# A change to a kernel

A Trainium2 kernel in raw Bass. Each change is traced through the code before it is run; then its result is given, and at the end why.

## The inputs

From the reference program:

~~~python
D_MODEL = 1024
BATCH = 1
SEQ = 1024
DEPTH = 1
DEC_BATCH = 8
DEC_SEQ = 4
PAST_LEN = 2048
PAGE_SIZE = 128
N_HEADS = 8
QK_NOPE = 64
QK_ROPE = 32
V_HEAD = 64
Q_RANK = 384
KV_RANK = 256
CONV_CH = 512
CONV_WIDTH = 31
D_ATT = N_HEADS * V_HEAD
D_MIX = D_ATT + CONV_CH
D_IN = Q_RANK + KV_RANK + QK_ROPE + 2 * CONV_CH
D_FF = 2816
PLE_DIM = 256
ROPE_BASE = 10000.0
EPS = 1e-6
Q_BLOCK = 128
SCALE = (QK_NOPE + QK_ROPE) ** -0.5
NEG_INF = -1e30
kernel_name = 'hymba_mla_conformer_macaron_ple_step'
~~~

The reference program's inputs, by name, type and shape:

~~~text
x_prompt: float32 [1, 1024, 1024]
x_sample: float32 [8, 4, 1024]
cache_ckv: float32 [1, 160, 128, 256]
cache_kpe: float32 [1, 160, 128, 32]
state_conv: float32 [1, 8, 30, 512]
page_table: int32 [8, 16]
p_prompt: float32 [1, 1, 1024, 256]
p_sample: float32 [1, 8, 4, 256]
g_ff1: float32 [1, 1024]
w1_gate: float32 [1, 1024, 2816]
w1_up: float32 [1, 1024, 2816]
w1_down: float32 [1, 2816, 1024]
g_mix: float32 [1, 1024]
w_in: float32 [1, 1024, 1696]
g_q: float32 [1, 384]
w_q_up: float32 [1, 384, 8, 96]
g_kv: float32 [1, 256]
w_uk: float32 [1, 256, 8, 64]
w_uv: float32 [1, 256, 8, 64]
conv_w: float32 [1, 31, 512]
conv_b: float32 [1, 512]
g_cn: float32 [1, 512]
b_cn: float32 [1, 512]
w_o: float32 [1, 1024, 1024]
g_ff2: float32 [1, 1024]
w2_gate: float32 [1, 1024, 2816]
w2_up: float32 [1, 1024, 2816]
w2_down: float32 [1, 2816, 1024]
g_ple: float32 [1, 1024]
w_pg: float32 [1, 1024, 1024]
b_pg: float32 [1, 1024]
w_pp: float32 [1, 256, 1024]
g_final: float32 [1024]
~~~

## The kernel

This version passes the check below. Parts that the changes do not touch are left out, as marked.

~~~python
from contextlib import ExitStack
import concourse.bass as bass
from concourse import mybir
P = 128
D_MODEL, SEQ, DEC_B, DEC_T = 1024, 1024, 8, 4
ROWS = SEQ + DEC_B * DEC_T
NRB = 3
RB = ROWS // NRB
KC = D_MODEL // P
D_FF = 2816
GROUPS = D_FF // (2 * P)
Q_RANK, KV_RANK, ROPE, NOPE, VH = 384, 256, 32, 64, 64
QC, VC = Q_RANK // P, KV_RANK // P
HEADS = 8
PAIRS = HEADS // 2
CONV_CH, TAPS = 512, 31
CC = CONV_CH // P
HIST = TAPS - 1
PAGE, N_PAGES = 128, 16
PAST = PAGE * N_PAGES
TH = HEADS * DEC_T
NEW = DEC_B * DEC_T
QB = SEQ // P
SCALE = (NOPE + ROPE) ** -0.5
EPS = 1e-6
RAW = 2
RING = 6
FFN_SLOTS = GROUPS * 6
WIN_TILES = 14
N_FF1 = 0
N_WIN = N_FF1 + FFN_SLOTS
N_WO = N_WIN + WIN_TILES
N_FF2 = N_WO + KC
N_PLE = N_FF2 + FFN_SLOTS
PLE_ORDER = ["pp0", "g0", "p0", "p1", "p2", "g1", "g2", "g3", "pp1", "g4", "g5", "g6", "g7"]
PLE_RING = {"pp0": 4, "g0": 5, "g1": 0, "g2": 1, "g3": 2, "pp1": 3, "g4": 5, "g5": 0, "g6": 1, "g7": 2}
N_ALL = N_PLE + len(PLE_ORDER)
FF2_RING = N_FF2 % RING
G_FF1, G_MIX, G_FF2, G_PLE, G_FIN = (KC * i for i in range(5))
G_Q = 5 * KC
G_KV = G_Q + QC
G_CN = G_KV + VC
B_CN = G_CN + CC
B_CONV = B_CN + CC
B_PG = B_CONV + CC
W_CONV = B_PG + KC
N_GAINS = W_CONV + CC * TAPS
PW_PE = 0
PW_NOPE = PW_PE + QC * 2 * ROPE
PW_UK = PW_NOPE + QC * P
PW_UV = PW_UK + VC * P
PW_UKT = PW_UV + VC * P
PW = PW_UKT + 2 * KV_RANK
DOWN = NRB * KC
T_FF1 = 0
T_WIN = T_FF1 + 6 * GROUPS
T_FF2 = T_WIN + CC * NRB
T_PLE = T_FF2 + 6 * GROUPS
Y_NORM1 = 0
Y_FF1 = Y_NORM1 + NRB
Y_WIN = Y_FF1 + DOWN * GROUPS + 2
WIN_SINGLES = ([(0, 0), (1, 0), (2, 0), "sum", (3, 0)] + [(j, r) for r in (1, 2) for j in range(4)]
               + [(j, r) for j in (4, 5) for r in range(NRB)])
Y_LAT = Y_WIN + len(WIN_SINGLES)
Y_LN = Y_LAT + 2 * NRB
Y_WO = Y_LN + 2 * NRB
WO_ORDER = ([(o, r) for o in (0, 1) for r in range(NRB)] + [(o, 0) for o in range(2, 8)]
# ... lines 68 to 70 left out
Y_PLE = Y_FF2 + DOWN * GROUPS + NRB
PLE_TILES = [(4 * half + i, r) for half in range(2) for r in range(NRB) for i in range(4)]
C96 = 3
K96 = (KV_RANK + ROPE) // C96
TOK = 256
TILES = PAST // TOK
LAST = 2 * TILES - 1
PPT = TOK // PAGE
LAT = KV_RANK + ROPE
BUFS = 4
LOOP_TAPS = QB
Z_PROJ = 12
class Tally:
    def __init__(self, eng, sem):
        self.eng, self.sem, self.n, self.off = eng, sem, 0, 0
    def hit(self, ins):
        ins.then_inc(self.sem, 1)
        self.n += 1
    def sync(self):
        self.eng.wait_ge(self.sem, self.off + self.n)
def program(nc, wstream, pairw, xT, hist, gains, trig, ident_d, tri_d, smask_d, cache,
            wuv_d, ptab_d, yT, ckvT, kpeT, convp, convs):
    f32, f32r, i32 = mybir.dt.float32, mybir.dt.float32r, mybir.dt.int32
    ALU, ACT, AX = mybir.AluOpType, mybir.ActivationFunctionType, mybir.AxisListType
    ctx = ExitStack()
    def scope():
        return ExitStack()
    def sb(st, name, shape, dt=f32):
        return st.enter_context(nc.sbuf_tensor(name, shape, dt))
    ident = sb(ctx, "ident", [P, P])
    ones = sb(ctx, "ones", [P, P])
    gain = sb(ctx, "gain", [P, N_GAINS])
# ... lines 103 to 120 left out
    SS = sb(zs, "SS", [P, 2, TOK + NEW])
# ... lines 122 to 129 left out
    sqs = sb(zb, "sqs", [P, QC, RB])
    vext = sb(zb, "vext", [P, CC, HIST + SEQ])
    vs = sb(zb, "vs", [P, CC, DEC_B, HIST + DEC_T])
# ... lines 133 to 157 left out
    V = sb(zc, "V", [P, QB, P])
# ... lines 159 to 174 left out
    PT = sb(zo, "PT", [P, 2, 2, SEQ])
    sb(zo, "pad_o2", [P, CC * ROWS - 4 * SEQ + CC * ROWS])
    cacc = sb(zo, "cacc", [P, CC, ROWS])
    zo.close()
    zb.close()
    ps = ctx.enter_context(nc.psum_tensor("ps", [P, 8, 512], f32))
    psf = ps[:, :, :].rearrange("p b n -> p (b n)")
    def sem(name):
        return ctx.enter_context(nc.semaphore(name))
    x_in = [sem(f"x_in{r}") for r in range(NRB)]
    const_in = sem("const_in")
    hist_in = sem("hist_in")
    raw_in = [sem(f"raw_in{i}") for i in range(RAW)]
    ready0 = sem("ready0")
# ... lines 189 to 197 left out
    n32_ready, n_high, n_ready = sem("n32_ready"), sem("n_high"), sem("n_ready")
# ... lines 199 to 210 left out
        sem(n) for n in ("ln_red", "ln_cent", "ln_sq", "ln_root", "ln_scaled", "ln_act", "ln_hi", "ln_lo"))
    c_in = [sem(f"c_in{i}") for i in range(BUFS)]
    c_used = sem("c_used")
    wuv_in = sem("wuv_in")
    lt_ready, lt_done = sem("lt_ready"), sem("lt_done")
    ss_ready, ss_max, ss_exp = sem("ss_ready"), sem("ss_max"), sem("ss_exp")
    pt_ready, pt_done = sem("pt_ready"), sem("pt_done")
    acc_done, olat_ready = sem("acc_done"), sem("olat_ready")
    ot_ready, ot_done = sem("ot_ready"), sem("ot_done")
    out_state = sem("out_state")
    dve_step, act_step = sem("dve_step"), sem("act_step")
    def rows(r):
        return slice(r * RB, (r + 1) * RB)
    def kap(i):
        return i if i < 4 else 4 + 2 * (i - 4)
    def load_tile(eng, n, seqs):
        if n >= BUFS:
            eng.wait_ge(c_used, n - BUFS + 1)
        grp, c = divmod(n, TILES)
        for j in seqs:
            for pg in range(PPT):
                at = (4 * grp + j) * N_PAGES + PPT * c + pg
                page = eng.value_load(ptab[0:1, at:at + 1], min_val=0, max_val=cache.shape[0] - 1)
                eng.dma_start(ctile[n % BUFS][:, j, pg, :], cache[page]).then_inc(c_in[n % BUFS], 16)
    block = ctx.enter_context(nc.Block())
    @block.sync
    def _(sp):
        for r in range(NRB):
            sp.dma_start(h[:, :, rows(r)], xT[:, :, rows(r)]).then_inc(x_in[r], 16)
            if r == 0:
                for s in range(RAW):
                    sp.dma_start(raw[s][:, :], wstream[s]).then_inc(raw_in[s], 16)
                sp.dma_start(gain[:, :], gains).then_inc(const_in, 16)
        sp.dma_start(ident[:, :], ident_d).then_inc(const_in, 16)
        sp.dma_start(tri[:, :], tri_d).then_inc(const_in, 16)
        sp.dma_start(smask[:, :, :], smask_d).then_inc(const_in, 16)
        sp.dma_start(ptab[:, :], ptab_d).then_inc(const_in, 16)
        with sp.Fori(0, (N_WO - RAW) // RAW) as g:
            for s in range(RAW):
# ... lines 250 to 254 left out
        with sp.Fori(1, PAIRS) as p:
            sp.wait_ge(proj_ready, Z_PROJ * p)
            sp.dma_start(pw[:, :], pairw[p]).then_inc(pw_in, 16)
        sp.wait_ge(const_in, 5 * 16)
        sp.wait_ge(proj_ready, Z_PROJ * PAIRS)
        load_tile(sp, 0, (0, 1, 2, 3))
        sp.wait_ge(rope_done, PAIRS)
        load_tile(sp, 1, (0, 1, 2, 3))
        sp.dma_start(wuv[:, :, :], wuv_d).then_inc(wuv_in, 16)
        sp.wait_ge(av_ready, PAIRS * QB)
        for n in range(2, LAST + 1):
            load_tile(sp, n, (0, 1, 2))
        sp.wait_ge(c_used, LAST + 1)
        for s in range(RAW):
            sp.dma_start(raw[(N_WO + s) % RAW][:, :], wstream[N_WO + s]).then_inc(raw_in[(N_WO + s) % RAW], 16)
# ... lines 270 to 278 left out
    def _(pool):
        nc.gpsimd.memset(ones[:, :], 1.0).then_inc(ready0, 1)
        nc.gpsimd.memset(stat[:, 23:24], EPS).then_inc(ready0, 1)
        nc.gpsimd.memset(stat[:, 16:17], 0.0).then_inc(pair_free, 2)
        nc.gpsimd.memset(stat[:, 17:18], 0.0).then_inc(one_free, 4)
        nc.gpsimd.memset(stat[:, 18:19], 0.0).then_inc(proj_free, 4)
        nc.gpsimd.memset(stat[:, 19:20], 0.0).then_inc(s_free, 2)
        nc.gpsimd.memset(stat[:, 20:21], 0.0).then_inc(t4_done, 1)
        nc.gpsimd.memset(stat[:, 21:22], 0.0).then_inc(t5_done, 1)
        nc.gpsimd.memset(stat[:, 22:23], 0.0).then_inc(av_lo, 2)
        pool.wait_ge(n_ready, 2 * NRB)
        nc.gpsimd.memset(vext[:, :, 0:HIST], 0.0).then_inc(ready0, 1)
        for c in range(CC):
            pool.dma_start(vs[:, c, :, 0:HIST], hist[:, c]).then_inc(hist_in, 16)
        pool.wait_ge(lat_norm, 2 * NRB)
        pool.dma_start(ckvT, ckv[:, :, :]).then_inc(out_state, 16)
        pool.wait_ge(kpe_ready, 1)
        pool.dma_start(kpeT, kpe[:, :]).then_inc(out_state, 16)
        pool.wait_ge(hist_in, 16 * CC)
        pool.wait_ge(pair_free, 2 + T_FF2)
        pool.dma_start(convp, vext[:, :, SEQ:SEQ + HIST]).then_inc(out_state, 16)
        for c in range(CC):
            pool.dma_start(convs[:, c], vs[:, c, :, DEC_T:DEC_T + HIST]).then_inc(out_state, 16)
        for r in range(NRB):
            pool.wait_ge(n32_ready, 4 * NRB + r + 1)
            pool.dma_start(yT[:, :, rows(r)], n32[:, :, :]).then_inc(y_out, 16)
        pool.wait_ge(y_out, 16 * NRB)
        pool.wait_ge(out_state, 16 * (3 + CC))
    @block.tensor
    def _(pe):
        def split_product(out, w_h, w_l, x_h, x_l, first, last):
            nc.tensor.matmul(out, w_l, x_h, start=first, stop=False)
            nc.tensor.matmul(out, w_h, x_l, start=False, stop=False)
            return nc.tensor.matmul(out, w_h, x_h, start=False, stop=last)
        def contract(out, ring, r, chunks=KC, src=(n_hi, n_lo), cols=0):
            for c in range(chunks):
                w = slice(cols + c * P, cols + (c + 1) * P)
                last = split_product(out, whi[ring][:, w], wlo[ring][:, w], src[0][:, c, rows(r)],
                                     src[1][:, c, rows(r)], c == 0, c == chunks - 1)
            return last
        def row_sum(y, wait_sem, wait_val, src):
            pe.wait_ge(wait_sem, wait_val)
            pe.wait_ge(one_free, y + 1)
            nc.tensor.matmul(ps[:, 4 + y % 4, 0:RB], ones[:, :], src, start=True, stop=True).then_inc(one_ready, 1)
        def norm_sum(norm, r, y):
            row_sum(y, sq_summed, NRB * norm + r + 1, red[:, :])
        def ffn(n0, t0, y0, norm, ring0):
            t0h = t0 - (CC * NRB if t0 else 0)
            def body(g, first, last):
                def hidden(t):
                    r, f = divmod(t, 2)
                    pe.wait_ge(w_split, 6 * g + (n0 + 2 * f + 1))
                    pe.wait_ge(n_ready, NRB * norm + r + 1)
                    pe.wait_ge(pair_free, 6 * g + (t0 + t + 1))
                    b = 2 * ((t0 + t) % 2)
                    contract(ps[:, b, 0:RB], (ring0 + 2 * f) % RING, r)
                    pe.wait_ge(w_split, 6 * g + (n0 + 2 * f + 2))
                    contract(ps[:, b + 1, 0:RB], (ring0 + 2 * f + 1) % RING, r).then_inc(pair_ready, 1)
                def down_part(o, r, f, y):
                    s = (ring0 + 4 + f) % RING
                    w = slice(o * P, (o + 1) * P)
                    return split_product(ps[:, 4 + y % 4, 0:RB], whi[s][:, w], wlo[s][:, w],
                                         hid_hi[:, f, rows(r)], hid_lo[:, f, rows(r)], f == 0, f == 1)
# ... lines 342 to 378 left out
            body(GROUPS - 1, False, True)
        pe.wait_ge(ready0, 2)
        norm_sum(0, 0, Y_NORM1)
        norm_sum(0, 1, Y_NORM1 + 1)
# ... lines 383 to 394 left out
        for c in range(CC):
            for r in range(NRB):
# ... lines 397 to 403 left out
                if 0 <= x < 2 * NRB:
                    row_sum(y, lat_red, x + 1, sqs[:, 0, :])
                    y += 1
        pe.wait_ge(const_in, 5 * 16)
        with pe.Fori(0, PAIRS) as p:
            pe.wait_ge(pw_in, 16 * p + 16)
            def proj(z, m, n, kc, col, width, rhs, col0=0):
                out = ps[0:m, 4 + z % 4, col0:col0 + n]
                for c in range(kc):
                    last = nc.tensor.matmul(out, pw[:, col + c * width:col + (c + 1) * width], rhs(c),
                                            start=(c == 0), stop=(c == kc - 1))
                return last
            for z in range(3):
                if z == 2:
                    pe.wait_ge(av_lo, QB * p + 2)
                pe.wait_ge(proj_free, Z_PROJ * p + (z + 1))
                proj(z, 2 * ROPE, RB, QC, PW_PE, 2 * ROPE, lambda c: cq[:, c, rows(z)]).then_inc(proj_ready, 1)
# ... lines 421 to 447 left out
            def scores(i):
                for hh in range(2):
                    pe.wait_ge(s_free, 2 * QB * p + (2 * i + hh + 1))
                    w = (i + 1) * P
                    for c in range(0, w, 512):
                        e = min(w, c + 512)
                        last = nc.tensor.matmul(psf[:, hh * 1024 + c:hh * 1024 + e], q[:, hh, i * P:(i + 1) * P],
                                                k[:, hh, c:e], start=True, stop=True)
                    last.then_inc(s_ready, 1)
            def transposes(i):
                for hh in range(2):
                    pe.wait_ge(p_norm, 2 * QB * p + (2 * i + hh + 1))
                    for c in range(0, i + 1, 4):
                        if i < 4:
# ... lines 462 to 464 left out
                        ready, done = ((t4_ready, t4_done), (t5_ready, t5_done))[bank - 4]
                        pe.wait_ge(done, 12 * p + (idx + 1))
                        for j in range(c, min(i + 1, c + 4)):
                            last = nc.tensor.transpose(ps[:, bank, (j - c) * P:(j - c + 1) * P],
                                                       pr[:, i % 2, hh, j * P:(j + 1) * P], ident[:, :])
                        last.then_inc(ready, 1)
            def values(i):
                pe.wait_ge(t4_done, 12 * p + (1 + kap(i + 1)))
                pe.wait_ge(t5_done, 12 * p + (1 + kap(i + 1)))
                pe.wait_ge(av_lo, QB * p + (i + 1))
                for j in range(i + 1):
                    for hh in range(2):
                        last = nc.tensor.matmul(ps[VH * hh:VH * (hh + 1), 6 + i % 2, 0:P],
                                                V[:, j, VH * hh:VH * (hh + 1)], PT[:, i % 2, hh, j * P:(j + 1) * P],
                                                start=(j == 0), stop=(j == i))
                last.then_inc(av_ready, 1)
# ... lines 481 to 488 left out
        def latents_T(n, j):
            x = 4 * n + j
            if x >= 2:
                pe.wait_ge(lt_done, x - 1)
            for pg in range(PPT):
                for c in range(C96):
                    last = nc.tensor.transpose(ps[0:K96, 2 * (x % 2) + pg, c * P:(c + 1) * P],
                                               ctile[n % BUFS][:, j, pg, c * K96:(c + 1) * K96], ident[:, :])
            last.then_inc(lt_ready, 1)
# ... lines 498 to 516 left out
        def sample_probs_T(n):
            pe.wait_ge(ss_exp, n + 1)
            if n:
                pe.wait_ge(pt_done, n)
            for pg in range(PPT):
                last = nc.tensor.transpose(ps[:, 6, pg * P:(pg + 1) * P], SS[:, n % 2, pg * P:(pg + 1) * P],
                                           ident[:, :])
            if n % TILES == TILES - 1:
                last = nc.tensor.transpose(ps[0:NEW, 6, TOK:TOK + P], SS[:, n % 2, TOK:TOK + NEW], ident[:, :])
            last.then_inc(pt_ready, 1)
# ... lines 527 to 544 left out
        def outputs_T(grp):
            pe.wait_ge(olat_ready, grp + 1)
            pe.wait_ge(ot_done, grp + 1)
            for c in range(VC):
                last = nc.tensor.transpose(ps[:, 7, KV_RANK + c * P:KV_RANK + (c + 1) * P], olat[:, c * P:(c + 1) * P],
                                           ident[:, :])
            last.then_inc(ot_ready, 1)
# ... lines 552 to 618 left out
    def _(act):
        step = Tally(act, act_step)
        def high(n, ring, idx=None, add=0):
            act.wait_ge(raw_in[n % RAW], 16 * (n // RAW + 1) + 8 * add)
            nc.scalar.activation(whi[ring][:, :], raw[n % RAW][:, :], ACT.Copy).then_inc(w_hi, 1)
        def squares(norm, r, sem_, val, src=h, dst=sq, ready=sq_ready, summed=sq_summed):
            act.wait_ge(sem_, val)
            kk = NRB * norm + r
            if kk:
                act.wait_ge(summed, kk)
            nc.scalar.activation(dst[:, :, :], src[:, :, rows(r)], ACT.Square).then_inc(ready, 1)
        def norm_high(norm, r):
            act.wait_ge(n32_ready, NRB * norm + r + 1)
            nc.scalar.activation(n_hi[:, :, rows(r)], n32[:, :, :], ACT.Copy).then_inc(n_high, 1)
        def norm_root(norm, r, y, then_high=True):
            act.wait_ge(one_ready, y + 1)
            if norm == 4 and r:
                act.wait_ge(n32_ready, NRB * norm + r)
            nc.scalar.activation(rstd[:, :], ps[:, 4 + y % 4, 0:RB], ACT.Sqrt, scale=1.0 / D_MODEL,
                                 bias=stat[:, 23:24]).then_inc(root, 1)
            if norm < 4 and then_high:
                norm_high(norm, r)
        def ffn(n0, t0, y0, norm, ring0, nexts):
            def body(g, first, last):
                def hidden(t):
                    r, f = divmod(t, 2)
                    act.wait_ge(pair_ready, 6 * g + (t0 + t + 1))
                    act.wait_ge(pair_free, 6 * g + (t0 + t + 1))
                    nc.scalar.activation(gact[:, t % 2, :], ps[:, 2 * ((t0 + t) % 2), 0:RB], ACT.Silu)\
                        .then_inc(act_gate, 1)
                    act.wait_ge(pair_free, 6 * g + (t0 + t + 3))
                    nc.scalar.activation(hid_hi[:, f, rows(r)], prod[:, t % 2, :], ACT.Copy).then_inc(hid_high, 1)
                def next_high(i):
                    if not last:
                        high(n0 + 6 + i, (ring0 + i) % RING, add=6 * g)
                    elif i < len(nexts):
                        high(*nexts[i])
# ... lines 656 to 685 left out
            body(GROUPS - 1, False, True)
        act.wait_ge(ready0, 2)
        high(N_FF1, 0)
        high(N_FF1 + 1, 1)
# ... lines 690 to 700 left out
        def lat_squares(m, r):
            n_src, c = ((cq, QC), (ckv, VC))[m]
            act.wait_ge(one_free, 4 + Y_WIN + WIN_SINGLES.index((4, 2)) + 1)
            if NRB * m + r:
                act.wait_ge(lat_norm, NRB * m + r)
            nc.scalar.activation(sqs[:, 0:c, :], n_src[:, :, rows(r)], ACT.Square).then_inc(lat_sq, 1)
        def gate(c, r):
            t = T_WIN + c * NRB + r
            act.wait_ge(pair_ready, t + 1)
            b = 2 * (t % 2) + 1
            if r < NRB - 1:
                nc.scalar.activation(vext[:, c, HIST + r * RB:HIST + (r + 1) * RB], ps[:, b, 0:RB], ACT.Sigmoid)\
                    .then_inc(act_gate, 1)
            else:
                nc.scalar.activation(vext[:, c, HIST + r * RB:HIST + SEQ], ps[:, b, 0:SEQ - r * RB], ACT.Sigmoid)
                nc.scalar.activation(vs[:, c, :, HIST:HIST + DEC_T],
                                     ps[:, b, SEQ - r * RB:RB].rearrange("p (b t) -> p b t", b=DEC_B), ACT.Sigmoid)\
                    .then_inc(act_gate, 1)
        def lat_root_(x):
            m, r = divmod(x, NRB)
            y = Y_LAT + x
            act.wait_ge(one_ready, y + 1)
            nc.scalar.activation(sqs[:, 1, :], ps[:, 4 + y % 4, 0:RB], ACT.Sqrt, scale=1.0 / (P * (QC, VC)[m]),
                                 bias=stat[:, 23:24]).then_inc(lat_root, 1)
# ... lines 725 to 738 left out
        with act.Fori(0, PAIRS) as p:
            def evac(z, dsts):
                act.wait_ge(proj_ready, Z_PROJ * p + (z + 1))
                for d, s in dsts:
                    last = nc.scalar.activation(d, s, ACT.Copy)
                last.then_inc(proj_free, 1)
# ... lines 745 to 759 left out
            def untile(i):
                for x in range(1 if i < 4 else 2):
                    act.wait_ge(t4_ready, 12 * p + (kap(i) + x + 1))
                    n = min(i + 1, 4) * P
                    nc.scalar.activation(PT[:, i % 2, x, 0:n], ps[:, 4, 0:n], ACT.Copy).then_inc(t4_done, 1)
            def high_av(i):
                act.wait_ge(av_ready, QB * p + (i + 1))
                nc.scalar.activation(n_hi[:, p, i * P:(i + 1) * P], ps[:, 6 + i % 2, 0:P], ACT.Copy).then_inc(av_hi, 1)
            for i in range(QB):
                if i:
                    untile(i - 1)
                for hh in range(2):
                    u = 2 * i + hh
                    act.wait_ge(s_max, 2 * QB * p + (u + 1))
                    w = (i + 1) * P
                    nc.scalar.activation(pr[:, i % 2, hh, 0:w], psf[:, 1024 * hh:1024 * hh + w], ACT.Exp,
# ... lines 776 to 780 left out
            high_av(QB - 1)
        act.wait_ge(const_in, 5 * 16)
        def latents_out(n, j):
            if n >= 2:
                act.wait_ge(ss_ready, n - 1)
            x = 4 * n + j
            act.wait_ge(lt_ready, x + 1)
            b = 2 * (x % 2)
            nc.scalar.activation(ttile[n % 2][:, j, :, :].rearrange("p c (g t) -> p g c t", g=PPT),
                                 ps[0:K96, b:b + 2, 0:C96 * P].rearrange("p g (c t) -> p g c t", c=C96), ACT.Copy)\
                .then_inc(lt_done, 1)
        def probs_out(n):
            act.wait_ge(pt_ready, n + 1)
            if n >= 2:
                act.wait_ge(c_used, n - 1)
            if n % TILES == TILES - 1:
                nc.scalar.activation(PT2[0:NEW, n % 2, PPT, :], ps[0:NEW, 6, TOK:TOK + P], ACT.Copy)
            nc.scalar.activation(PT2[:, n % 2, 0:PPT, :], ps[:, 6, 0:TOK].rearrange("p (g t) -> p g t", g=PPT), ACT.Copy)\
                .then_inc(pt_done, 1)
        def sample_exp(n):
            act.wait_ge(ss_max, n + 1)
            if n >= 2:
                act.wait_ge(pt_ready, n - 1)
                act.wait_ge(acc_done, n - 1)
            m, e, neg = n % 2, (n - 1) % 2, stat[:, 2 + n % 2:3 + n % 2]
            if n % TILES:
                nc.scalar.activation(stat[:, 4 + m:5 + m], stat[:, e:e + 1], ACT.Exp, bias=neg, scale=SCALE)
            w = TOK + (NEW if n % TILES == TILES - 1 else 0)
            nc.scalar.activation(SS[:, m, 0:w], ps[:, 4 + m, 0:w], ACT.Exp, bias=neg, scale=SCALE,
                                 accum_out=stat[:, 6 + m:7 + m]).then_inc(ss_exp, 1)
        act.wait_ge(av_ready, PAIRS * QB)
        load_tile(act, 2, (3,))
        load_tile(act, 3, (3,))
        for n in range(LAST + 3):
            for j in range(4):
                if n <= LAST:
                    latents_out(n, j)
                if j == 1 and n >= 2:
                    probs_out(n - 2)
            if 1 <= n <= LAST + 1:
                sample_exp(n - 1)
            if BUFS <= n + 2 <= LAST:
                load_tile(act, n + 2, (3,))
        act.wait_ge(av_ready, PAIRS * QB + 1)
        nc.scalar.activation(n_hi[:, 0:PAIRS, SEQ:ROWS], ps[:, 6, 0:PAIRS * NEW].rearrange("p (a n) -> p a n", a=PAIRS),
                             ACT.Copy).then_inc(av_hi, 1)
        for r in range(NRB):
            act.wait_ge(ln_cent, r + 1)
            nc.scalar.activation(lnsq[:, :, :], cacc[:, :, rows(r)], ACT.Square).then_inc(ln_sq, 1)
            y = Y_LN + 2 * r + 1
            act.wait_ge(one_ready, y + 1)
            nc.scalar.activation(sqs[:, 2, :], ps[:, 4 + y % 4, 0:RB], ACT.Sqrt, scale=1.0 / CONV_CH,
# ... lines 833 to 838 left out
            act.wait_ge(ln_act, CC * (r + 1))
            nc.scalar.activation(n_hi[:, CC:KC, rows(r)], cacc[:, :, rows(r)], ACT.Copy).then_inc(ln_hi, 1)
        for o in range(KC):
            if o >= RING:
                act.wait_ge(one_ready, Y_WO + NRB * (o - RING + 1))
            high(N_WO + o, (N_WO + o) % RING)
        def wo_y(tile):
            return Y_WO + WO_ORDER.index(tile)
# ... lines 847 to 865 left out
        for i, (o, r) in enumerate(PLE_TILES):
# ... lines 867 to 869 left out
            nc.scalar.activation(gact[:, t % 2, :], ps[:, 2 * (t % 2), 0:RB], ACT.Sigmoid,
                                 bias=gain[:, B_PG + o:B_PG + o + 1]).then_inc(act_gate, 1)
            if i == 2:
                norm_root(3, 2, Y_PLE - 1)
# ... lines 874 to 883 left out
    def _(ve):
        step = Tally(ve, dve_step)
        def low(n, ring, add=0):
            ve.wait_ge(w_hi, n + 1 + add)
            nc.vector.tensor_tensor(wlo[ring][:, :], raw[n % RAW][:, :], whi[ring][:, :].bitcast(f32), ALU.subtract)\
                .then_inc(w_split, 1)
        def norm_sum(norm, r, y):
            ve.wait_ge(sq_ready, NRB * norm + r + 1)
            if y is not None:
                ve.wait_ge(one_ready, y + 1)
            nc.vector.tensor_reduce(red[:, :], sq[:, :, :].rearrange("p c n -> p n c"), AX.X, ALU.add)\
                .then_inc(sq_summed, 1)
        def norm_recip(norm, r):
            ve.wait_ge(root, NRB * norm + r + 1)
            nc.vector.reciprocal(rstd[:, :], rstd[:, :]).then_inc(one_free, 1)
# ... lines 899 to 913 left out
        def add_tile(o, r, y, factor, base=0):
            ve.wait_ge(one_ready, base + (y + 1))
            nc.vector.scalar_tensor_tensor(out=h[:, o, rows(r)], in0=ps[:, 4 + y % 4, 0:RB], scalar=factor,
                                           in1=h[:, o, rows(r)], op0=ALU.mult, op1=ALU.add).then_inc(one_free, 1)
        def ffn(n0, t0, y0, norm, ring0, nexts, g_this, g_next):
            t0h = t0 - (CC * NRB if t0 else 0)
            def body(g, first, last):
                def hidden(t):
                    r, f = divmod(t, 2)
                    ve.wait_ge(act_gate, 6 * g + (t0 + t + 1))
                    nc.vector.tensor_tensor(prod[:, t % 2, :], gact[:, t % 2, :],
                                            ps[:, 2 * ((t0 + t) % 2) + 1, 0:RB], ALU.mult).then_inc(pair_free, 1)
                    ve.wait_ge(hid_high, 6 * g + (t0h + t + 1))
                    nc.vector.tensor_tensor(hid_lo[:, f, rows(r)], prod[:, t % 2, :],
                                            hid_hi[:, f, rows(r)].bitcast(f32), ALU.subtract).then_inc(hid_ready, 1)
                def next_low(i):
                    if not last:
                        low(n0 + 6 + i, (ring0 + i) % RING, 6 * g)
                    elif i < len(nexts):
                        low(*nexts[i])
                def adds(r, lo, hi):
                    for o in range(lo, hi):
                        add_tile(o, r, y0 + KC * r + (r if last else 0) + o, 0.5, DOWN * g)
# ... lines 937 to 973 left out
        norm_sum(0, 0, None)
        ve.wait_ge(const_in, 5 * 16)
        norm_sum(0, 1, Y_NORM1)
        norm_apply(0, 0, Y_NORM1, G_FF1)
# ... lines 978 to 984 left out
        def take(j, r):
            yy = Y_WIN + WIN_SINGLES.index((j, r))
            ve.wait_ge(one_ready, yy + 1)
            dst = (cq[:, j, rows(r)] if j < QC else ckv[:, j - QC, rows(r)] if j < QC + VC else kpe[:, rows(r)])
            src = ps[:, 4 + yy % 4, 0:RB] if j < QC + VC else ps[0:ROPE, 4 + yy % 4, 0:RB]
            nc.vector.tensor_copy(dst, src).then_inc(one_free, 1)
        def lat_sum(m, r):
            ve.wait_ge(lat_sq, NRB * m + r + 1)
            for x in range(1, (QC, VC)[m]):
                last = nc.vector.tensor_tensor(sqs[:, 0, :], sqs[:, 0, :], sqs[:, x, :], ALU.add)
                if x < (QC, VC)[m] - 1:
                    step.hit(last)
                    step.sync()
            last.then_inc(lat_red, 1)
        def lat_apply(m, r):
            src, c, g0 = ((cq, QC, G_Q), (ckv, VC, G_KV))[m]
            yy = Y_LAT + NRB * m + r
            ve.wait_ge(lat_root, NRB * m + r + 1)
            nc.vector.reciprocal(sqs[:, 1, :], sqs[:, 1, :]).then_inc(one_free, 1)
            ve.wait_ge(one_free, 4 + yy + 1)
            for x in range(c):
                last = nc.vector.scalar_tensor_tensor(out=src[:, x, rows(r)], in0=src[:, x, rows(r)],
                                                      scalar=gain[:, g0 + x:g0 + x + 1], in1=sqs[:, 1, :],
                                                      op0=ALU.mult, op1=ALU.mult)
            last.then_inc(lat_norm, 1)
        def glu(c, r):
# ... lines 1011 to 1013 left out
            if r < NRB - 1:
                v = vext[:, c, HIST + r * RB:HIST + (r + 1) * RB]
                nc.vector.tensor_tensor(v, v, ps[:, b, 0:RB], ALU.mult).then_inc(pair_free, 1)
            else:
                v = vext[:, c, HIST + r * RB:HIST + SEQ]
                nc.vector.tensor_tensor(v, v, ps[:, b, 0:SEQ - r * RB], ALU.mult)
                v = vs[:, c, :, HIST:HIST + DEC_T]
                nc.vector.tensor_tensor(v, v, ps[:, b, SEQ - r * RB:RB].rearrange("p (b t) -> p b t", b=DEC_B),
                                        ALU.mult).then_inc(pair_free, 1)
        for tile in WIN_SINGLES:
            if tile == "sum":
# ... lines 1025 to 1052 left out
        S0, S1 = ckv[:, 0, SEQ:ROWS], ckv[:, 1, SEQ:ROWS]
        for dst, src in ((newT[:, 0, :], S0[0:K96]), (newT[0:32, 1, :], S0[K96:P]), (newT[32:64, 1, :], S1[0:32]),
                         (newT[64:K96, 1, :], S1[32:64]), (newT[0:64, 2, :], S1[64:P]),
                         (newT[64:K96, 2, :], kpe[:, SEQ:ROWS])):
            nc.vector.tensor_copy(dst, src)
        nc.vector.tensor_copy(k[NOPE:NOPE + ROPE, 0, :], kpe[:, 0:SEQ])
        nc.vector.tensor_copy(k[NOPE:NOPE + ROPE, 1, :], kpe[:, 0:SEQ]).then_inc(kpe_ready, 1)
        ve.wait_ge(ready0, 3)
        ve.wait_ge(hist_in, 16 * CC)
        per_pair = 3 + 2 + 2 * LOOP_TAPS + 16 * 3
        done_before = step.n
        with ve.Fori(0, PAIRS) as p:
            step.off = per_pair * p
            ve.wait_ge(proj_free, Z_PROJ * p + (4 + 3))
            nc.vector.memset(stat[:, 22:23], 0.0)
            step.hit(nc.vector.stream_shuffle(qsw[:, :], qraw[:, :], swap))
            step.sync()
            step.hit(nc.vector.tensor_tensor(qraw[:, :], qraw[:, :], cs[:, 0, :], ALU.mult))
            step.hit(nc.vector.tensor_tensor(qsw[:, :], qsw[:, :], cs[:, 1, :], ALU.mult))
            step.sync()
            nc.vector.tensor_tensor(q[NOPE:NOPE + ROPE, 0, :], qraw[0:ROPE, :], qsw[0:ROPE, :], ALU.add)
            nc.vector.tensor_tensor(q[NOPE:NOPE + ROPE, 1, :], qraw[ROPE:2 * ROPE, :], qsw[ROPE:2 * ROPE, :],
                                    ALU.add).then_inc(rope_done, 1)
            ve.wait_ge(rope_done, p + 1)
            for hh in range(2):
                step.hit(nc.vector.tensor_copy(qabs[NOPE:K96, 2, :, bass.ds(8 * p + 4 * hh, 4)],
                                               q[NOPE:NOPE + ROPE, hh, SEQ:ROWS].rearrange("p (b t) -> p b t", b=DEC_B)))
            def tap(x):
                w = gain[:, bass.ds(p * TAPS + (W_CONV + x), 1)]
                out_s = cacc[:, p, SEQ:ROWS].rearrange("p (b t) -> p b t", b=DEC_B)
                if x == 0:
                    b = gain[:, bass.ds(p + B_CONV, 1)]
                    step.hit(nc.vector.tensor_scalar(cacc[:, p, 0:SEQ], vext[:, p, 0:SEQ], w, b, ALU.mult, ALU.add))
                    step.hit(nc.vector.tensor_scalar(out_s, vs[:, p, :, 0:DEC_T], w, b, ALU.mult, ALU.add))
                else:
                    step.sync()
                    step.hit(nc.vector.scalar_tensor_tensor(out=cacc[:, p, 0:SEQ], in0=vext[:, p, x:x + SEQ],
                                                            scalar=w, in1=cacc[:, p, 0:SEQ], op0=ALU.mult, op1=ALU.add))
                    step.hit(nc.vector.scalar_tensor_tensor(out=out_s, in0=vs[:, p, :, x:x + DEC_T], scalar=w,
                                                            in1=out_s, op0=ALU.mult, op1=ALU.add))
            def untile(i):
                for x in range(1 if i < 4 else 2):
                    ve.wait_ge(t5_ready, 12 * p + (kap(i) + x + 1))
                    if i < 4:
                        nc.vector.tensor_copy(PT[:, i % 2, 1, 0:(i + 1) * P], ps[:, 5, 0:(i + 1) * P])\
                            .then_inc(t5_done, 1)
                    else:
                        nc.vector.tensor_copy(PT[:, i % 2, x, 512:(i + 1) * P], ps[:, 5, 0:(i - 3) * P])\
                            .then_inc(t5_done, 1)
            def low_av(i):
                ve.wait_ge(av_hi, QB * p + (i + 1))
                nc.vector.tensor_tensor(n_lo[:, p, i * P:(i + 1) * P], ps[:, 6 + i % 2, 0:P],
                                        n_hi[:, p, i * P:(i + 1) * P].bitcast(f32), ALU.subtract).then_inc(av_lo, 1)
            for i in range(QB):
                for hh in range(2):
                    u = 2 * i + hh
                    ve.wait_ge(s_ready, 2 * QB * p + (u + 1))
                    diag = psf[:, 1024 * hh + i * P:1024 * hh + (i + 1) * P]
                    step.hit(nc.vector.tensor_tensor(diag, diag, tri[:, :], ALU.add))
                    step.sync()
                    step.hit(nc.vector.reduce_max(stat[:, u % 4:u % 4 + 1], psf[:, 1024 * hh:1024 * hh + (i + 1) * P], AX.X))
                    step.sync()
                    nc.vector.tensor_scalar(stat[:, 4 + u % 4:5 + u % 4], stat[:, u % 4:u % 4 + 1], -SCALE, None,
                                            ALU.mult).then_inc(s_max, 1)
                if i:
                    untile(i - 1)
                tap(i)
                for hh in range(2):
                    u = 2 * i + hh
                    ve.wait_ge(s_free, 2 * QB * p + (2 + u + 1))
                    step.hit(nc.vector.reciprocal(stat[:, 12 + u % 4:13 + u % 4], stat[:, 8 + u % 4:9 + u % 4]))
                    step.sync()
                    w = (i + 1) * P
                    nc.vector.tensor_scalar(pr[:, i % 2, hh, 0:w], pr[:, i % 2, hh, 0:w],
                                            stat[:, 12 + u % 4:13 + u % 4], None, ALU.mult).then_inc(p_norm, 1)
                if i:
                    low_av(i - 1)
            untile(QB - 1)
            low_av(QB - 1)
            assert step.n - done_before == per_pair, (step.n - done_before, per_pair)
        step.off = 0
        step.n = done_before + per_pair * PAIRS
        step.sync()
        taps = [(c, x) for x in range(LOOP_TAPS, TAPS) for c in range(CC)]
        written = [0] * CC
        def convolve(n):
            for c, x in taps[:n]:
                w = gain[:, W_CONV + c * TAPS + x:W_CONV + c * TAPS + x + 1]
                if written[c]:
                    ve.wait_ge(dve_step, written[c])
                step.hit(nc.vector.scalar_tensor_tensor(out=cacc[:, c, 0:SEQ], in0=vext[:, c, x:x + SEQ], scalar=w,
                                                        in1=cacc[:, c, 0:SEQ], op0=ALU.mult, op1=ALU.add))
                out_s = cacc[:, c, SEQ:ROWS].rearrange("p (b t) -> p b t", b=DEC_B)
                step.hit(nc.vector.scalar_tensor_tensor(out=out_s, in0=vs[:, c, :, x:x + DEC_T], scalar=w,
                                                        in1=out_s, op0=ALU.mult, op1=ALU.add))
                written[c] = step.n
            del taps[:n]
        def sample_max(n):
            m, e = n % 2, (n - 1) % 2
            ve.wait_ge(ss_ready, n + 1)
            bank = ps[:, 4 + m, :]
            w = TOK
            if n % TILES == TILES - 1:
                w += NEW
                step.hit(nc.vector.tensor_tensor(bank[:, TOK:w], bank[:, TOK:w], smask[:, n // TILES, :], ALU.add))
                step.sync()
            if n >= 1:
                ve.wait_ge(ss_exp, n)
            if n % TILES:
                step.hit(nc.vector.reduce_max(stat[:, 10:11], bank[:, 0:w], AX.X))
                step.sync()
                step.hit(nc.vector.tensor_tensor(stat[:, m:m + 1], stat[:, 10:11], stat[:, e:e + 1], ALU.max))
            else:
                step.hit(nc.vector.reduce_max(stat[:, m:m + 1], bank[:, 0:w], AX.X))
            step.sync()
            nc.vector.tensor_scalar(stat[:, 2 + m:3 + m], stat[:, m:m + 1], -SCALE, None, ALU.mult).then_inc(ss_max, 1)
        def accumulate(n):
            m, e = n % 2, (n - 1) % 2
            ve.wait_ge(c_used, n + 1)
            alpha, total, before = (stat[:, x:x + 1] for x in (4 + m, 8 + m, 8 + e))
            if n % TILES:
                step.hit(nc.vector.scalar_tensor_tensor(out=total, in0=before, scalar=alpha,
                                                        in1=stat[:, 6 + m:7 + m], op0=ALU.mult, op1=ALU.add))
                nc.vector.scalar_tensor_tensor(out=olat[:, :], in0=olat[:, :], scalar=alpha, in1=ps[:, 7, 0:KV_RANK],
                                               op0=ALU.mult, op1=ALU.add).then_inc(acc_done, 1)
            else:
                step.hit(nc.vector.tensor_copy(total, stat[:, 6 + m:7 + m]))
                nc.vector.tensor_copy(olat[:, :], ps[:, 7, 0:KV_RANK]).then_inc(acc_done, 1)
            ve.wait_ge(acc_done, n + 1)
            if n % TILES == TILES - 1:
                step.sync()
                step.hit(nc.vector.reciprocal(stat[:, 12:13], total))
                step.sync()
                nc.vector.tensor_scalar(olat[:, :], olat[:, :], stat[:, 12:13], None, ALU.mult).then_inc(olat_ready, 1)
        def take_outputs(grp):
            ve.wait_ge(ot_ready, grp + 2)
            nc.vector.tensor_copy(olatT[:, :, grp, :], ps[:, 7, KV_RANK:2 * KV_RANK].rearrange("p (c n) -> p c n", c=VC))\
                .then_inc(ot_done, 1)
        ve.wait_ge(ot_ready, 1)
        nc.vector.tensor_copy(ckvnew[:, :], ps[0:NEW, 7, KV_RANK:2 * KV_RANK]).then_inc(ot_done, 1)
        for n in range(LAST + 3):
            convolve(3)
            if 1 <= n <= LAST + 1:
                sample_max(n - 1)
            convolve(3)
            if n == TILES + 2:
                take_outputs(0)
            if n >= 2:
                accumulate(n - 2)
        take_outputs(1)
        assert not taps
        ve.wait_ge(av_hi, PAIRS * QB + 1)
        nc.vector.tensor_tensor(n_lo[:, 0:PAIRS, SEQ:ROWS], ps[:, 6, 0:PAIRS * NEW].rearrange("p (a n) -> p a n", a=PAIRS),
                                n_hi[:, 0:PAIRS, SEQ:ROWS].bitcast(f32), ALU.subtract).then_inc(av_lo, 1)
        step.sync()
        for r in range(NRB):
            c = cacc[:, :, rows(r)]
            for m in range(2):
                y = Y_LN + 2 * r + m
                if m == 0:
                    src = c
                    if r:
                        ve.wait_ge(ln_lo, r)
                else:
                    ve.wait_ge(ln_sq, r + 1)
                    src = lnsq[:, :, :]
                nc.vector.tensor_reduce(sqs[:, 0, :], src.rearrange("p c n -> p n c"), AX.X, ALU.add).then_inc(ln_red, 1)
                ve.wait_ge(one_ready, y + 1)
                if m == 0:
# ... lines 1222 to 1226 left out
                else:
                    ve.wait_ge(ln_root, r + 1)
                    nc.vector.reciprocal(sqs[:, 2, :], sqs[:, 2, :]).then_inc(one_free, 1)
                    ve.wait_ge(one_free, 4 + y + 1)
                    nc.vector.tensor_tensor(c, c, sqs[:, 2:3, :].broadcast_to([P, CC, RB]), ALU.mult)\
# ... lines 1232 to 1237 left out
        def wo_y(tile):
            return Y_WO + WO_ORDER.index(tile)
# ... lines 1240 to 1287 left out
def kernel(x_prompt, x_sample, cache_ckv, cache_kpe, state_conv, page_table, p_prompt, p_sample,
# ... lines 1289 to 1295 left out
    def A(x):
        return np.asarray(x)
    def by_chunk(v):
        return A(v).reshape(-1, P).T
    def cols(w):
        w = A(w)
        kk, nn = w.shape[0] // P, w.shape[1] // P
        return w.reshape(kk, P, nn, P).transpose(2, 1, 0, 3).reshape(nn, P, kk * P)
    def ffn_slots(wg, wu, wd):
        g, u, d = cols(wg[0]), cols(wu[0]), A(wd[0]).reshape(-1, P, D_MODEL)
        s = np.stack([g[0::2], u[0::2], g[1::2], u[1::2], d[0::2], d[1::2]], axis=1)
        return s.reshape(-1, P, 1024)
# ... lines 1308 to 1339 left out
    pos = np.concatenate([np.arange(SEQ), np.tile(PAST + np.arange(DEC_T), DEC_B)]).astype(f)
    ang = (pos[:, None] * inv[None, :]).astype(f).T
    cos, sin = np.cos(ang), np.sin(ang)
    trig = np.stack([np.tile(np.concatenate([cos, cos]), (2, 1)), np.tile(np.concatenate([-sin, sin]), (2, 1))], axis=1)
# ... lines 1344 to 1359 left out
    for name, a in ins.items():
        a = np.ascontiguousarray(a)
        arrays[f"in_{name}"] = a
        args.append(nc.dram_tensor(f"in_{name}", a.shape, mybir.dt.from_np(a.dtype), kind="ExternalInput").ap())
    for name, shape in outs.items():
        args.append(nc.dram_tensor(f"out_{name}", shape, mybir.dt.float32, kind="ExternalOutput").ap())
    program(nc, *args)
    r = run_bass_kernel_spmd(nc, [arrays], core_ids=[0]).results[0]
    def rowsT(a):
        return a.transpose(2, 1, 0).reshape(ROWS, -1)
# ... lines 1370 to 1376 left out
~~~

## The check

Each version is built for the chip and then run in the instruction-level simulator with its race detector on. The run must end, and the outputs must be finite and agree with the reference within bounds. A version can fail by a data race, a semaphore race, a deadlock, NaN or inf, wrong values, a read of memory that it has not written, or a refusal by the build. The simulator fills memory that was never written with NaN and refuses most reads of bytes that still belong to an earlier tile. The race detector takes semaphore waits and drains, with what follows from them, as order. Queue order serves between TensorE's matmuls and transposes, except in the row-tile case below; on another engine it does not order a compute instruction's write after an earlier compute instruction's read, whatever the distance. It also counts as data races, when nothing orders them, two engines on one PSUM bank and 32-partition quadrant, reads included; two matmuls from different row tiles of one tiling mode into one bank and quadrant; and two Pool instructions in which different Q7 cores both read or both write the same 16 partitions, the cores being counted from each operand's start partition. A wait on an engine's compute instruction covers its earlier compute instructions. Most reads of SBUF or PSUM bytes last written under another tensor's name are refused, padding included.

## Change 1, to the kernel above

~~~diff
--- before.py
+++ after.py
@@ -78,7 +78,7 @@
 PPT = TOK // PAGE
 LAT = KV_RANK + ROPE
 BUFS = 4
-LOOP_TAPS = QB
+POOL_FIRST = 8
 Z_PROJ = 12
 class Tally:
     def __init__(self, eng, sem):
@@ -219,16 +219,24 @@
     ot_ready, ot_done = sem("ot_ready"), sem("ot_done")
     out_state = sem("out_state")
     dve_step, act_step = sem("dve_step"), sem("act_step")
+    pool_tap = sem("pool_tap")
     def rows(r):
         return slice(r * RB, (r + 1) * RB)
     def kap(i):
         return i if i < 4 else 4 + 2 * (i - 4)
-    def load_tile(eng, n, seqs):
+    def tap_operands(c, x):
+        def by_seq(a):
+            return a.rearrange("p (b t) -> p b t", b=DEC_B)
+        flat = sqs[:, :, :].rearrange("p c n -> p (c n)")
+        return (((cacc[:, c, 0:SEQ], vext[:, c, x:x + SEQ], flat[:, 0:SEQ]),
+                 (by_seq(cacc[:, c, SEQ:ROWS]), vs[:, c, :, x:x + DEC_T], by_seq(flat[:, SEQ:ROWS]))),
+                gain[:, W_CONV + c * TAPS + x:W_CONV + c * TAPS + x + 1], gain[:, B_CONV + c:B_CONV + c + 1])
+    def load_tile(eng, n, seqs, pages=range(PPT)):
         if n >= BUFS:
             eng.wait_ge(c_used, n - BUFS + 1)
         grp, c = divmod(n, TILES)
         for j in seqs:
-            for pg in range(PPT):
+            for pg in pages:
                 at = (4 * grp + j) * N_PAGES + PPT * c + pg
                 page = eng.value_load(ptab[0:1, at:at + 1], min_val=0, max_val=cache.shape[0] - 1)
                 eng.dma_start(ctile[n % BUFS][:, j, pg, :], cache[page]).then_inc(c_in[n % BUFS], 16)
@@ -299,6 +307,26 @@
         pool.dma_start(convp, vext[:, :, SEQ:SEQ + HIST]).then_inc(out_state, 16)
         for c in range(CC):
             pool.dma_start(convs[:, c], vs[:, c, :, DEC_T:DEC_T + HIST]).then_inc(out_state, 16)
+        pool.wait_ge(ready0, 3)
+        pool.wait_ge(const_in, 5 * 16)
+        done = 0
+        for c, x in [(1, x) for x in range(POOL_FIRST)] + [(c, x) for x in range(TAPS) for c in (2, 3)]:
+            both, w, b = tap_operands(c, x)
+            if x == 0:
+                for acc, src, _ in both:
+                    last = nc.gpsimd.tensor_scalar(acc, src, w, b, ALU.mult, ALU.add)
+                last.then_inc(pool_tap, 1)
+                done += 1
+                continue
+            pool.wait_ge(pool_tap, done)
+            for _, src, product in both:
+                last = nc.gpsimd.tensor_scalar(product, src, w, None, ALU.mult)
+            last.then_inc(pool_tap, 1)
+            pool.wait_ge(pool_tap, done + 1)
+            for acc, _, product in both:
+                last = nc.gpsimd.tensor_tensor(acc, acc, product, ALU.add)
+            last.then_inc(pool_tap, 1)
+            done += 2
         for r in range(NRB):
             pool.wait_ge(n32_ready, 4 * NRB + r + 1)
             pool.dma_start(yT[:, :, rows(r)], n32[:, :, :]).then_inc(y_out, 16)
@@ -817,10 +845,10 @@
                     latents_out(n, j)
                 if j == 1 and n >= 2:
                     probs_out(n - 2)
+                if j % 2 and BUFS <= n + 1 <= LAST:
+                    load_tile(act, n + 1, (3,), (j // 2,))
             if 1 <= n <= LAST + 1:
                 sample_exp(n - 1)
-            if BUFS <= n + 2 <= LAST:
-                load_tile(act, n + 2, (3,))
         act.wait_ge(av_ready, PAIRS * QB + 1)
         nc.scalar.activation(n_hi[:, 0:PAIRS, SEQ:ROWS], ps[:, 6, 0:PAIRS * NEW].rearrange("p (a n) -> p a n", a=PAIRS),
                              ACT.Copy).then_inc(av_hi, 1)
@@ -1059,7 +1087,7 @@
         nc.vector.tensor_copy(k[NOPE:NOPE + ROPE, 1, :], kpe[:, 0:SEQ]).then_inc(kpe_ready, 1)
         ve.wait_ge(ready0, 3)
         ve.wait_ge(hist_in, 16 * CC)
-        per_pair = 3 + 2 + 2 * LOOP_TAPS + 16 * 3
+        per_pair = 3 + 2 + 16 * 3
         done_before = step.n
         with ve.Fori(0, PAIRS) as p:
             step.off = per_pair * p
@@ -1077,19 +1105,6 @@
             for hh in range(2):
                 step.hit(nc.vector.tensor_copy(qabs[NOPE:K96, 2, :, bass.ds(8 * p + 4 * hh, 4)],
                                                q[NOPE:NOPE + ROPE, hh, SEQ:ROWS].rearrange("p (b t) -> p b t", b=DEC_B)))
-            def tap(x):
-                w = gain[:, bass.ds(p * TAPS + (W_CONV + x), 1)]
-                out_s = cacc[:, p, SEQ:ROWS].rearrange("p (b t) -> p b t", b=DEC_B)
-                if x == 0:
-                    b = gain[:, bass.ds(p + B_CONV, 1)]
-                    step.hit(nc.vector.tensor_scalar(cacc[:, p, 0:SEQ], vext[:, p, 0:SEQ], w, b, ALU.mult, ALU.add))
-                    step.hit(nc.vector.tensor_scalar(out_s, vs[:, p, :, 0:DEC_T], w, b, ALU.mult, ALU.add))
-                else:
-                    step.sync()
-                    step.hit(nc.vector.scalar_tensor_tensor(out=cacc[:, p, 0:SEQ], in0=vext[:, p, x:x + SEQ],
-                                                            scalar=w, in1=cacc[:, p, 0:SEQ], op0=ALU.mult, op1=ALU.add))
-                    step.hit(nc.vector.scalar_tensor_tensor(out=out_s, in0=vs[:, p, :, x:x + DEC_T], scalar=w,
-                                                            in1=out_s, op0=ALU.mult, op1=ALU.add))
             def untile(i):
                 for x in range(1 if i < 4 else 2):
                     ve.wait_ge(t5_ready, 12 * p + (kap(i) + x + 1))
@@ -1116,7 +1131,6 @@
                                             ALU.mult).then_inc(s_max, 1)
                 if i:
                     untile(i - 1)
-                tap(i)
                 for hh in range(2):
                     u = 2 * i + hh
                     ve.wait_ge(s_free, 2 * QB * p + (2 + u + 1))
@@ -1133,18 +1147,23 @@
         step.off = 0
         step.n = done_before + per_pair * PAIRS
         step.sync()
-        taps = [(c, x) for x in range(LOOP_TAPS, TAPS) for c in range(CC)]
+        taps = ([(0, x) for x in range(POOL_FIRST)]
+                + [(c, x) for x in range(POOL_FIRST, TAPS) for c in (0, 1)])
         written = [0] * CC
         def convolve(n):
             for c, x in taps[:n]:
-                w = gain[:, W_CONV + c * TAPS + x:W_CONV + c * TAPS + x + 1]
                 if written[c]:
                     ve.wait_ge(dve_step, written[c])
-                step.hit(nc.vector.scalar_tensor_tensor(out=cacc[:, c, 0:SEQ], in0=vext[:, c, x:x + SEQ], scalar=w,
-                                                        in1=cacc[:, c, 0:SEQ], op0=ALU.mult, op1=ALU.add))
-                out_s = cacc[:, c, SEQ:ROWS].rearrange("p (b t) -> p b t", b=DEC_B)
-                step.hit(nc.vector.scalar_tensor_tensor(out=out_s, in0=vs[:, c, :, x:x + DEC_T], scalar=w,
-                                                        in1=out_s, op0=ALU.mult, op1=ALU.add))
+                elif c == 1:
+                    ve.wait_ge(pool_tap, 2 * POOL_FIRST - 1)
+                both, w, b = tap_operands(c, x)
+                for acc, src, _ in both:
+                    if x:
+                        last = nc.vector.scalar_tensor_tensor(out=acc, in0=src, scalar=w, in1=acc, op0=ALU.mult,
+                                                              op1=ALU.add)
+                    else:
+                        last = nc.vector.tensor_scalar(acc, src, w, b, ALU.mult, ALU.add)
+                step.hit(last)
                 written[c] = step.n
             del taps[:n]
         def sample_max(n):
@@ -1191,10 +1210,10 @@
         ve.wait_ge(ot_ready, 1)
         nc.vector.tensor_copy(ckvnew[:, :], ps[0:NEW, 7, KV_RANK:2 * KV_RANK]).then_inc(ot_done, 1)
         for n in range(LAST + 3):
-            convolve(3)
+            convolve(1 + n % 2)
             if 1 <= n <= LAST + 1:
                 sample_max(n - 1)
-            convolve(3)
+            convolve(2 - n % 2)
             if n == TILES + 2:
                 take_outputs(0)
             if n >= 2:
@@ -1205,6 +1224,7 @@
         nc.vector.tensor_tensor(n_lo[:, 0:PAIRS, SEQ:ROWS], ps[:, 6, 0:PAIRS * NEW].rearrange("p (a n) -> p a n", a=PAIRS),
                                 n_hi[:, 0:PAIRS, SEQ:ROWS].bitcast(f32), ALU.subtract).then_inc(av_lo, 1)
         step.sync()
+        ve.wait_ge(pool_tap, 2 * POOL_FIRST - 1 + 2 * (2 * TAPS - 1))
         for r in range(NRB):
             c = cacc[:, :, rows(r)]
             for m in range(2):
~~~

### Trace

**Step 1. Hunks in order.**
- `LOOP_TAPS` is replaced by `POOL_FIRST = 8`.
- New semaphore `pool_tap`. New `tap_operands`, which names `cacc`, `vext`, `vs`, `gain` and a flat view of `sqs` as product scratch. `load_tile` gains `pages`.
- Pool: two waits (`ready0`, `const_in`), then a loop of `tensor_scalar` and `tensor_tensor` over chunk 1 taps 0..7 and chunks 2, 3 taps 0..30. It writes `cacc` and `sqs`.
- Act: the sequence-3 load of tile n+2 after `sample_exp` becomes single-page loads of tile n+1 at j = 1, 3. It touches `ctile`, `c_in` and `c_used`.
- DVE: `per_pair` drops the tap hits. `tap(x)` and its call are removed.
- DVE: new `taps` list. `convolve` waits on `pool_tap` for chunk 1 and makes one `step.hit` per tap.
- `convolve` counts become `1 + n % 2` and `2 - n % 2`.
- DVE waits on `pool_tap` before the layer norm.

**Step 2. Do the counts agree?**
- `per_pair` = 3 + 2 + 48 = 53. The loop hits are shuffle 1, two multiplies, two `qabs` copies and 16 × 3, also 53.
- DVE taps: 8 + 2 × 23 = 54. `range(LAST + 3)` has 18 trips of 3 taps, so 54, and `assert not taps` holds.
- Pool increments: chunk 1 gives 1 + 7 × 2 = 15, which is `2 * POOL_FIRST - 1`. Chunks 2 and 3 give 2 × 61 = 122. The total 137 equals the final wait, 15 + 2 × 61.
- Each chunk gets taps 0..30 exactly once.

The removed `tap` took only its own `step.sync()` calls with it.

**Step 3. Shapes and legality.**
- RB = 352, so `sqs` is 3 × 352 = 1056 = ROWS, and `flat[:, SEQ:ROWS]` ends on the last element.
- All Pool operands are SBUF, fp32 and start at partition 0 over 128 partitions. Core k therefore reads and writes partitions 16k..16k+15 in every instruction, and no two cores meet on one group.
- No PSUM operand appears and no new space is allocated.

**Step 4. Is Pool ordered against itself?**
- (1,0) increments to 1.
- (1,1) waits for 1, forms both products, increments to 2, waits for 2, adds, and increments to 3.
- (1,7) ends at 15.
- (2,0) and (3,0) have no wait, but they write fresh `cacc` chunks; `done` = 17.
- (2,1) waits for 17, which covers the add of (1,7) that read `sqs`.
- (3,30) waits for 135, then 136, and ends at 137.

Every wait names the full count issued so far, so its meeting set is unique. The increment on `last` covers the earlier instruction of its pair.

**Step 5. Are Pool's inputs written?** `pool.wait_ge(pair_free, 2 + T_FF2)` waits for 2 + 66 + 12 = 80, the increment of the twelfth `glu`, which is the last writer of `vext` and `vs`. The history is covered by `ready0` ≥ 3 and `hist_in` ≥ 64, and `gain` by `const_in` ≥ 80. The outgoing `convp` and `convs` DMAs only read.

**Step 6. Is `sqs` free when Pool first writes it, at (1,1)?** Pool's `flat[:, 0:SEQ]` covers `sqs[:, 0]`, `sqs[:, 1]` and most of `sqs[:, 2]`. The earlier users are:
- Act `lat_squares` and `lat_root_`
- PE `row_sum(y, lat_red, x + 1, sqs[:, 0, :])`
- DVE `lat_sum` and `lat_apply`

Pool has already passed `pool.wait_ge(lat_norm, 2 * NRB)`. The sixth increment comes from the last `lat_apply`, which waited `lat_root` ≥ 6. That root waited `one_ready` from the last row sum, which waited `lat_red`, which followed `lat_sq`. All the printed users are behind it.

Rope lines 1025 to 1052 are left out. Pool's `kpe_ready` wait is met by a later DVE instruction and covers any DVE use there. The `evac` destinations (745 to 759) are left out.

**Step 7. The later users of `sqs` and `cacc`.** The layer norm's `tensor_reduce(sqs[:, 0, :], src…)` follows the new wait for 137. Act's `lnsq` square waits `ln_cent`. Its `sqs[:, 2, :]` root waits `one_ready` from a row sum whose input is `ln_red` (PE lines left out). Both lie behind the DVE wait in the printed chain.

**Step 8. Does the earlier first write of `cacc` meet another tensor's bytes?** Before the change, chunk c was first written in pair c of the attention loop. Now chunks 1..3 are written by Pool from the end of `glu`. `cacc` sits in scope `zo` behind padding, so its bytes are shared with other scopes, and most allocations (133 to 174) are left out.

The printed lines give `PT` 4096 elements plus a pad of 4224 − 4096 + 4224 = 4352, so `cacc` starts two blocks of 4224 past `PT`. In the old code chunk 0 was written in pair 0 while the attention tensors were live, and chunk 3 in pair 3. A tensor under chunks 1..3 that lived only through the early pairs is not shown. Pool's start is behind all twelve `glu` instructions and `kpe_ready`, which covers the preceding phase's matmuls through `pair_ready`. A user of those bytes between that point and pair 0 or later cannot be excluded from the printed lines.

**Step 9. DVE `convolve`.**
- (0,0) overwrites `cacc[:, 0]` using the bias.
- (0,1) waits `dve_step` ≥ `written[0]`, the hit on the second instruction, which covers the first.
- Tap index 9 is (1,8): `written[1]` = 0, so it waits `pool_tap` ≥ 15.
- (1,30) waits for (1,29).

Pool then touches only chunks 2 and 3. Pool's loop waits only on `pool_tap`, so no cycle forms. The Trainium skill, "SBUF — State Buffer", states that the shared DVE/GpSimd port is a lock held for one instruction, which is a delay only.

**Step 10. Act loads: coverage and deadlock.** For n = 3..14 the loads cover tiles 4..15, page `j // 2` = 0 at j = 1 and page 1 at j = 3. With the preloaded tiles 2 and 3, each tile still gets 8 DMAs.

Tile 4 (n = 3) waits `c_used` ≥ 1, tile 9 waits ≥ 6, and tile 15 waits ≥ 12. In general this is n − 2, the values of tile n − 3. Those need `probs_out(n - 3)`, issued in trip n − 1. At j = 1, `probs_out(n - 2)` has already waited `c_used` ≥ n − 3 for n ≥ 4.

The old wait, at the end of trip n, was for n − 1, so the new one is weaker by one tile but earlier in the trip. Could PE place values(n − 3) behind something that needs `latents_out(n, 2)`? The PE order (481 to 618 in part) is left out. The old end-of-trip n − 1 wait was `c_used` ≥ n − 2, the same value at an earlier point in Act's order. The new wait is therefore met whenever the old one was.

**Step 11. Is PE blocked by the later load?** Tile n + 1 is needed by `latents_T(n + 1, ·)`. Page 1 is issued after `latents_out(n, 3)`, which needs `latents_T(n, 3)` and `ss_ready` ≥ n − 1. `latents_T(n + 1, 0)` itself waits `lt_done` for (n, 2).

At j = 1, Act needs `pt_ready` for n − 2, as before. If PE issued that after its tile n + 1 wait a cycle would form; the unseen order decides this. Act's own order puts `probs_out(n - 2)` between `latents_out(n, 1)` and `latents_out(n, 2)`, and `latents_T(n + 1, 0)` needs (n, 2) done, so PE must already issue it earlier.

For `c_in`, increments for tile n + 1 follow the `c_used` wait, which is after PE's wait for the previous tile in that slot.

**Step 12. Weighing.** No printed line gives a certain fault. The riskiest new access is Pool's write to `sqs`, closed by `pool.wait_ge(lat_norm, 2 * NRB)` and the `kpe_ready` wait before it and the wait for 137 after it. The open risks are aliasing under `cacc` or unseen `sqs` users (a race), then a builder refusal of the Pool operands. The version is expected to pass.

Verdict before the run: it passes the check (chance of passing: 66 in 100).

### Result

The version passed the check.

## Why change 1 passed

A near version failed with a data race:

~~~text
RaceCondition: Single-core race (core 0)
READ(vext) without proper synchronization with prior op WRITE(vext) which is Pool instruction #14, but this READ is only synchronized with Pool instructions through #8.
Prior Instruction I-1568 :  PL Memset wait:S[n_ready]>=6 out=[dt.float32@vext_set:[[4216, 128], [1054, 4], [1, 30]]] mode=Const constant=0  update:S[ready0]++1
[cut]
~~~

From that version to this one:

~~~diff
--- before.py
+++ after.py
@@ -308,4 +308,6 @@
         for c in range(CC):
             pool.dma_start(convs[:, c], vs[:, c, :, DEC_T:DEC_T + HIST]).then_inc(out_state, 16)
+        pool.wait_ge(ready0, 3)
+        pool.wait_ge(const_in, 5 * 16)
         done = 0
         for c, x in [(1, x) for x in range(POOL_FIRST)] + [(c, x) for x in range(TAPS) for c in (2, 3)]:
~~~

The exposed place is Pool's first compute read of `vext`; the earlier `convp` DMA reads other columns. The loop opens with tap (1, 0), whose source `vext[:, c, x:x + SEQ]` begins in the history columns zeroed by `nc.gpsimd.memset(vext[:, :, 0:HIST], 0.0).then_inc(ready0, 1)`. Writer and reader share the Pool queue, but the near version's message shows that this did not count as order: the read was synchronized with Pool instructions only through #8, while the memset I-1568 is #14. The Trainium skill, "GPSIMD Engine Reference", likewise states that completion gates only what waits on an instruction's semaphore and does not hold back the next Pool instruction; the stale read it measured is between different cores.

`pool.wait_ge(ready0, 3)` closes the gap: `ready0` has three printed increments, the memsets of `ones`, `stat[:, 23:24]` and `vext`, so 3 includes I-1568. The reader is cut from the message and is likely the first Pool tap. In the original kernel DVE did these reads behind `ve.wait_ge(ready0, 3)`. `pool.wait_ge(const_in, 5 * 16)` covers the five constant DMAs, among them `gain`; a version lacking only that wait is not run.

Each core here reads the partitions it zeroed, so harm on the chip without the wait is unclear and not run.

The trace in hindsight. Step 5 decided it: it tied the history columns to `ready0` ≥ 3 and `gain` to `const_in` ≥ 80. Step 12 ranked the `sqs` scratch as the riskiest access; the near version failed on the `vext` history read instead.



Steps 6 (`evac` destinations), 7 (PE layer-norm lines), 8 (allocations under `cacc`), 10 and 11 (PE order) rested on left-out lines. The pass settles these for the simulator: no race on bytes under `cacc` or `sqs`, no deadlock from the moved Act loads, no refusal of the Pool operands.

To carry over. When work that reads a buffer moves to Pool, carry over the old engine's order behind each writer of that buffer, by the same wait or one that covers it, including a wait (or an explicit drain) for a memset that Pool itself issued earlier; the shared queue did not count as order for that read.
